# A change to a kernel

A Trainium2 kernel in raw Bass. Each change is traced through the code before it is run; then its result is given, and at the end why.

## The inputs

From the reference program:

~~~python
D_MODEL = 1024
BATCH = 1
SEQ = 256
DEPTH = 4
N_MIXERS = 3
PLE_DIM = 256
D_FF = 2816
EPS = 1e-6
HG_HEADS = 8
HG_DK = D_MODEL // HG_HEADS
HG_DV = D_MODEL // HG_HEADS
HG_CHUNK = 64
ML_HEADS = 4
ML_DQK = D_MODEL // 2 // ML_HEADS
ML_DV = D_MODEL // ML_HEADS
ML_CHUNK = 64
ML_GATE_CAP = 15.0
SW_HEADS = 16
SW_KV_HEADS = 4
SW_GROUP = SW_HEADS // SW_KV_HEADS
SW_HD = 64
WINDOW = 128
SW_BLOCK = 128
N_A = (DEPTH + 2) // 3
N_B = (DEPTH + 1) // 3
N_C = DEPTH // 3
DEPTH_2 = 1
HEAD_DIM = 64
BRANCH_WIDTH = D_MODEL // 2
A_GROUPS = ((128, 1), (512, 4), (2048, 16))
A_HEADS = BRANCH_WIDTH // HEAD_DIM
B_HEADS = BRANCH_WIDTH // HEAD_DIM
B_KV_HEADS = B_HEADS // 4
M_HEADS = 4
M_HEAD_DIM = BRANCH_WIDTH // M_HEADS
N_MEM = 256
GRID_W = 64
ROPE_THETA = 10000.0
Q_BLOCK = 128
NORM_EPS = 1e-6
NEG_INF = -1e30
N_BRANCHES = 3
A_QKV = 3 * len(A_GROUPS) * A_HEADS * HEAD_DIM
B_Q = B_HEADS * HEAD_DIM
B_KV = B_KV_HEADS * HEAD_DIM
M_Q = M_HEADS * M_HEAD_DIM
def setup_inputs(seed=0):
    out = dict(first_inputs(seed))
    for name, value in second_inputs(seed + 1).items():
        if name != "x":
            out[name + "_2"] = value
    return out
def setup_inputs(seed=0):
    import zlib
    import numpy as np
    out = dict(_drawn_inputs(seed))
    spreads = {}
    factors = {'hg_g_norm': 3.362,
     'ml_norm': 6.156,
     'sw_q_norm': 8.0,
     'sw_k_norm': 8.0,
     'sw_sinks': 117.573,
     'b_merge_2': 3.172,
     'q_norm_2': 3.883,
     'k_norm_2': 14.668,
     'g_mem_2': 9.524,
     'w_br_a_2': 3.67,
     'g_post_2': 5.481}
    for name, (base, spread) in spreads.items():
        noise = np.random.default_rng([zlib.crc32(name.encode()), seed]).standard_normal(out[name].shape)
        drawn = base * np.exp(spread * noise) if base else spread * noise
        out[name] = __import__('jax').numpy.asarray(drawn.astype(out[name].dtype))
    for name, factor in factors.items():
        out[name] = (out[name] * factor).astype(out[name].dtype)
    return out
~~~

## The kernel

This version passes the check below. Parts that the changes do not touch are left out, as marked.

~~~python
from contextlib import ExitStack
import numpy as np
import concourse.bass as bass
# ... lines 4 to 9 stand in the diff
AX_X = mybir.AxisListType.X
P = 128
T = 256
TB = T // P
D_MODEL = 1024
KC = D_MODEL // P
D_FF = 2816
# ... lines 17 to 33 left out
M_HEADS = 4
RES = 4
BRANCHES = (1, 2, 0)
UNIT = 2048
RAW = 4
SPLIT = 3
BANKS = 4
# ... lines 41 to 47 stand in the diff
    "hg": dict(units=20, banks=20, norms=1, resid=KC, hg=1),
    "ml": dict(units=16, banks=16, norms=1, resid=KC, ml=1),
    "sw": dict(units=10, banks=10, norms=1, resid=KC, sw=1),
    "second": dict(units=55, banks=49, norms=1, resid=KC, second=1),
}
PHASES = [(k, l) for l in range(DEPTH) for k in ("ffn", ("hg", "ml", "sw")[l % 3], "ffn", "ple")]
PHASES.append(("second", 0))
def starts(phases):
    done, out = {}, []
    for kind, _ in phases:
# ... lines 58 to 76 left out
def weight_units(inputs, phases):
    a = {k: np.asarray(v) for k, v in inputs.items()}
    ffn = 0
    for kind, layer in phases:
        if kind == "ffn":
            gu, down = a["w_ffn_gu"][layer, ffn % 2], a["w_ffn_down"][layer, ffn % 2]
            ffn += 1
            def up(j):
                return columns_unit(gu, np.concatenate([span(P * j, P), span(D_FF + P * j, P)]))
            for j in range(HCH):
                yield up(j)
# ... lines 88 to 90 left out
        elif kind == "ple":
# ... lines 92 to 94 left out
        elif kind == "hg":
            w = a["hg_w_in"][layer // 3]
            for part in (1, 0, 2, 3):
                for u in range(4):
                    yield columns_unit(w, span(part * D_MODEL + 256 * u))
# ... lines 100 to 117 left out
def second_units(a):
# ... lines 119 to 135 left out
    for half in range(2):
        for part in range(3):
            for g in range(A_GROUPS):
                yield columns_unit(w, span(part * gh + g * 512 + 256 * half))
# ... lines 140 to 192 left out
    mantissa, exponent = np.frexp(v)
# ... lines 194 to 267 left out
def build(nc, phases, x_t, p_t, mem_t, weights, smalls_d, post_rows, c_common, c_levels, c_swa, c_second, out):
    begin = starts(phases)
    NU = begin[-1]["units"]
    with ExitStack() as ctx:
# ... lines 272 to 276 left out
        w_hi = sb("w_hi", [P, SPLIT, UNIT], F32R)
        w_lo = sb("w_lo", [P, SPLIT, UNIT], F32R)
        x = sb("x", [P, KC, T])
        left_parts = sb("left", [P, KC, 2, T], F32R)
        right_parts = sb("right", [P, KC, 2, T], F32R)
        left = (left_parts[:, :, 0], left_parts[:, :, 1], left_parts)
        right = (right_parts[:, :, 0], right_parts[:, :, 1], right_parts)
# ... lines 284 to 286 left out
        rstd = sb("rstd", [P, T])
# ... lines 288 to 295 left out
        ps = ctx.enter_context(nc.psum_tensor("ps", [P, 8, 512], F32))
# ... lines 297 to 310 left out
        weights_hi = sem("weights_hi")
        weights_split = sem("weights_split")
        weights_used = sem("weights_used")
        bank_read = sem("bank_read")
# ... lines 315 to 324 left out
        small_parts = sem("small_parts")
# ... lines 326 to 339 left out
        idle_operand = sem("idle_operand")
# ... lines 341 to 348 left out
        nphase = len(phases)
        def at(i, what):
            return begin[i].get(what, 0)
        def rcols(i):
            return sum(k not in ("ffn", "ple") for k, _ in phases[:i])
        def operands(i):
            trades = min(sum(k == "ple" for k, _ in phases[:i]), DEPTH - 1)
# ... lines 356 to 361 left out
            if j < MO_HIDDEN:
                return operands(i)[1][2][:, j if j < 4 else j + 2]
            return hidden[:, j - MO_HIDDEN]
        def both(parts):
            return parts.rearrange("p a t -> p (a t)")
        def up_bank(i, j):
            order = (2, 0, 1, 3)
# ... lines 369 to 376 stand in the diff
        def arrival(i):
            if i > 0 and phases[i - 1][0] == "ffn":
                return [c for u in LATE for c in (2 * u, 2 * u + 1)]
            return list(range(KC))
        def acc_pair(i, u, part):
            b = acc_bank(i, 2 * u)
            return ps[:, b:b + 2, part * T:(part + 1) * T]
        def norm_bank(i):
            return bank(at(i, "banks") + 3) if phases[i][0] == "ple" else ps[:, 7, :]
        def next_gain(i):
            kind, layer = phases[i]
            if kind == "second":
                return S_GPRE
            place = {"hg": 1, "ml": 1, "sw": 1, "ple": 3}.get(kind)
            if place is None:
                place = 2 if i > 0 and phases[i - 1][0] in ("hg", "ml", "sw") else 0
# ... lines 393 to 395 left out
        FFN_T = [chunks(UNIT + T + 2 * T * i, 2) for i in range(2)]
        FFN_SMALL = chunks(UNIT + 5 * T, 2)
# ... lines 398 to 460 left out
        def head_half(h):
            return slice((h % 2) * HD, (h % 2 + 1) * HD)
        def quad_groups(Q, K, V, pairs, window):
            out = []
            for quad in range(pairs):
                for n in range(TB):
                    k0 = P if window and n == 0 else 0
                    g = dict(slots=4, width=256, k0=k0, scale=HD ** -0.5, scores=[], values=[], quad=quad, n=n)
                    for hh in range(4):
                        r, slot = head_half(hh), (hh % 2) * 2 + hh // 2
                        c = 2 * quad + hh // 2
                        kv = 2 * (quad // 2) + hh % 2
                        keys = slice(0, T - k0)
# ... lines 474 to 532 left out
        def _(sp):
# ... lines 534 to 542 left out
            with sp.Fori(1, rounds) as it:
                for i in range(RAW):
                    sp.wait_ge(weights_split, RAW * it + (i + 1 - RAW))
                    sp.dma_start(raw[:, i, :], weights[RAW * it + i]).then_inc(raw_full[i], 16)
            for n in range(rounds * RAW, NU):
                sp.wait_ge(weights_split, n + 1 - RAW)
                sp.dma_start(raw[:, n % RAW, :], weights[n]).then_inc(raw_full[n % RAW], 16)
            for part in range(4):
                sp.wait_ge(out_ready, part + 1)
# ... lines 552 to 555 left out
        def _(pool):
# ... lines 557 to 571 left out
            for i, (kind, layer) in enumerate(phases):
                if kind == "ple":
# ... lines 574 to 578 left out
                elif kind == "second":
                    pool.wait_ge(p_loaded, 16 * at(i, "ple"))
# ... lines 581 to 586 left out
        def _(pe):
            def passes(w, a, k, wc, ac, w_first):
                for wp, ap in ((w_hi, a[0]), (w_lo, a[0]), (w_hi, a[1])):
                    weight = wp[:, w, wc]
                    act = ap[:, k, ac]
                    yield (weight, act) if w_first else (act, weight)
            def project(n, e, a, operand_ready=None, by=1, ring=BANKS, besides={}, order=range(KC)):
                pe.wait_ge(weights_split, n + 1)
                pe.wait_ge(bank_read, e + 1 + BANKS - ring)
                for place, k in enumerate(order):
# ... lines 597 to 600 left out
                    for half in range(2):
                        wc = slice(k * 256 + half * P, k * 256 + (half + 1) * P)
                        for j, (l, r) in enumerate(passes(n % SPLIT, a, k, wc, slice(0, T), True)):
                            last = nc.tensor.matmul(bank(e, ring)[:, half * T:(half + 1) * T], l, r,
                                                    start=(place == 0 and j == 0 and half == 0),
                                                    stop=(place == KC - 1 and j == 2), skip_group_check=True)
                last.then_inc(weights_used, 1)
            def project_tokens(n, e, a, ring=BANKS, besides={}, operand_ready=None, second_bank=None, first_block=None):
                pe.wait_ge(weights_split, n + 1)
                pe.wait_ge(bank_read, e + 1 + BANKS - ring)
                for b in range(TB):
                    for k in range(KC):
# ... lines 613 to 616 left out
                        wc = slice(k * 256, (k + 1) * 256)
                        for j, (l, r) in enumerate(passes(n % SPLIT, a, k, wc, slice(b * P, (b + 1) * P), False)):
# ... lines 619 to 623 left out
                last.then_inc(weights_used, 1)
            def rows(n, a, slot, first, last_unit, cleared=None, finished=None):
                pe.wait_ge(weights_split, n + 1)
                for c in range(KC):
                    if cleared and c % 2 == 0:
                        pe.wait_ge(cleared[0], cleared[1] + cleared[2] * (c // 2))
                    for k in range(2):
                        wc = slice(k * D_MODEL + c * P, k * D_MODEL + (c + 1) * P)
                        for j, (l, r) in enumerate(passes(n % SPLIT, a, slot + k, wc, slice(0, T), True)):
                            last = nc.tensor.matmul(ps[:, 4 + c // 2, (c % 2) * T:(c % 2 + 1) * T], l, r,
                                                    start=(first and k == 0 and j == 0 and c % 2 == 0),
                                                    stop=(last_unit and k == 1 and j == 2), skip_group_check=True)
                    if finished and c % 2 and c < KC - 1:
                        last.then_inc(finished, 1)
                last.then_inc(weights_used, 1)
            def norm_sums(i):
                if i == 0:
                    pe.wait_ge(consts_loaded, 16)
                if phases[i][0] == "ple":
                    pe.wait_ge(bank_read, at(i, "banks") + 4)
                pe.wait_ge(square_sum, i + 1)
                if phases[i + 1:i + 2] == [("second", 0)]:
# ... lines 646 to 648 left out
                if phases[i][0] == "second":
# ... lines 650 to 653 left out
            def token_columns(i):
                pe.wait_ge(rstd_ready, i + 1)
                for b in range(TB):
                    last = nc.tensor.matmul(norm_bank(i)[:, 256 + b:257 + b], rstd[0:1, b * P:(b + 1) * P],
                                            ones[0:1, 0:1], start=True, stop=True)
                last.then_inc(rcol_sums, 1)
            def ffn(i):
                n0, e0, h0 = at(i, "units"), at(i, "banks"), at(i, "hidden")
                x0 = KC * i
                def up(j, operand_ready=None, parts=False):
                    w, e = (n0 + j) % SPLIT, e0 + j
                    pe.wait_ge(*((first_split, 1) if parts else (weights_split, n0 + j + 1)))
                    pe.wait_ge(bank_read, e + 1)
                    for k in range(KC):
                        if parts and k == KC // 2:
                            pe.wait_ge(weights_split, n0 + j + 1)
                        if operand_ready:
# ... lines 671 to 697 stand in the diff
                def into(c, w, wc, j, start, folded):
                    o = ps[:, acc_bank(i, c), :]
                    a = hidden_parts(i, j)
                    if not folded:
                        nc.tensor.matmul(o, w_hi[:, w, wc], both(a), start=start, stop=False, skip_group_check=True)
                        return nc.tensor.matmul(o[:, T:2 * T], w_lo[:, w, wc], a[:, 0], start=False, stop=True,
                                                skip_group_check=True)
                    nc.tensor.matmul(o[:, 0:T], w_hi[:, w, wc], a[:, 0], start=False, stop=False, skip_group_check=True)
                    nc.tensor.matmul(o[:, 0:T], w_lo[:, w, wc], a[:, 0], start=False, stop=False, skip_group_check=True)
                    return nc.tensor.matmul(o[:, 0:T], w_hi[:, w, wc], a[:, 1], start=False, stop=True,
                                            skip_group_check=True)
                def first_down():
                    n = n0 + HCH
                    pe.wait_ge(weights_split, n + 1)
                    pe.wait_ge(hidden_ready, h0 + 2)
                    for c in sorted(range(KC), key=last_up):
                        pe.wait_ge(bank_read, e0 + last_up(c) + 5)
                        for k in range(2):
                            wc = slice(k * D_MODEL + c * P, k * D_MODEL + (c + 1) * P)
                            last = into(c, n % SPLIT, wc, k, start=(k == 0), folded=False)
                    last.then_inc(weights_used, 1)
                def down(d):
# ... lines 720 to 722 left out
                    pe.wait_ge(weights_split, n + 1)
                    pe.wait_ge(hidden_ready, h0 + r0 // P + 4)
                    if folded:
                        pe.wait_ge(acc_folded, 2 * at(i, "acc") + d + 3 - STEPS)
                    for c in range(c0 // P, c0 // P + 4):
                        for k in range(4):
                            wc = slice(k * 512 + c % 4 * P, k * 512 + (c % 4 + 1) * P)
                            last = into(c, n % SPLIT, wc, r0 // P + k, start=False, folded=folded)
# ... lines 731 to 738 stand in the diff
                next_up(2)
                pe.wait_ge(rstd_ready, i + 1)
                for j in range(3, HCH):
                    next_up(j)
                first_down()
                for d in range(1, STEPS):
                    down(d)
            def ple(i):
                n0, e0, x0 = at(i, "units"), at(i, "banks"), KC * i
                pe.wait_ge(p_ready, at(i, "ple") + 1)
                rows(n0, MO, 4, True, True, cleared=(x_updated, x0 + 1, 1))
                pe.wait_ge(x_updated, x0 + KC - 1)
                project(n0 + 1, e0, XG, (xg_ready, x0), besides={6: lambda: norm_sums(i)}, order=arrival(i))
                project(n0 + 2, e0 + 1, XG)
                project(n0 + 3, e0 + 2, XG)
                pe.wait_ge(rstd_ready, i + 1)
                if phases[i + 1:i + 2] == [("second", 0)]:
                    pe.wait_ge(own[i + 1]["memrs"], 1)
                    project(n0 + 4, e0 + 3, XG)
                    return
                n = n0 + 4
                pe.wait_ge(weights_split, n + 1)
                pe.wait_ge(bank_read, e0 + 4)
                for half in range(2):
                    if half:
                        pe.wait_ge(bank_read, e0 + 2 + 5)
                    for k in range(KC):
                        wc = slice(k * 256 + half * P, k * 256 + (half + 1) * P)
                        for j, (l, r) in enumerate(passes(n % SPLIT, XG, k, wc, slice(0, T), True)):
                            last = nc.tensor.matmul(bank(e0 + 3 - half)[:, half * T:(half + 1) * T], l, r,
                                                    start=(k == 0 and j == 0), stop=(k == KC - 1 and j == 2),
                                                    skip_group_check=True)
                    last.then_inc(weights_used if half else ple_half, 1)
            def mixer_head(i):
                n0, e0 = at(i, "units"), at(i, "banks")
                project(n0, e0, XG, (xg_ready, KC * i), order=arrival(i))
                project(n0 + 1, e0 + 1, XG)
                norm_sums(i)
                project(n0 + 2, e0 + 2, XG)
                token_columns(i)
                project(n0 + 3, e0 + 3, XG)
# ... lines 780 to 782 left out
            def w_out_by_halves(i, n, e):
                ready = 4 * rcols(i)
                for part in range(2):
                    for u in range(2):
                        if part == 0:
                            pe.wait_ge(weights_split, n + u + 1)
                            pe.wait_ge(bank_read, e + u + 3)
                        for k in range(4 * part, 4 * part + 4):
                            if u == 0:
                                pe.wait_ge(mo_ready, ready + k // 2 + 1)
                            for half in range(2):
                                wc = slice(k * 256 + half * P, k * 256 + (half + 1) * P)
                                for j, (l, r) in enumerate(passes((n + u) % SPLIT, MO, k, wc, slice(0, T), True)):
                                    last = nc.tensor.matmul(bank(e + u)[:, half * T:(half + 1) * T], l, r,
                                                            start=(k == 0 and j == 0 and half == 0),
                                                            stop=(k == KC - 1 and j == 2), skip_group_check=True)
                        if part == 1:
                            last.then_inc(weights_used, 1)
                for u in range(2, 4):
                    project(n + u, e + u, MO)
            def hg(i):
# ... lines 804 to 806 left out
                for u in range(4, 8):
                    project(n0 + u, e0 + u, XG)
# ... lines 809 to 818 left out
                def level(l):
# ... lines 820 to 824 left out
                    for half in range(2):
                        pe.wait_ge(m["qk"], 2 * l + half + 1)
                        for g in range(8):
                            at_ = (8 * half + g) * P
                            queries = P if w == HD else HD
                            for t in range(P // queries):
                                own_half = slice(at_ + t * HD, at_ + t * HD + queries)
# ... lines 832 to 885 left out
            def ml(i):
# ... lines 887 to 916 left out
                for h in range(ML_HEADS):
                    pe.wait_ge(m["w"], h + 1)
                    w0, w1 = ML_W[:, h, 0:T], ML_W[:, h, T:T + P]
                    for d in range(2):
                        v = ML_V[:, :, h * ML_DV + d * P:h * ML_DV + (d + 1) * P]
                        nc.tensor.matmul(ps[:, h, d * T:(d + 1) * T], v[:, 0], w0, start=True, stop=False,
                                         skip_group_check=True)
                        last = nc.tensor.matmul(ps[:, h, d * T + P:(d + 1) * T], v[:, 1], w1, start=False, stop=True,
                                                skip_group_check=True)
# ... lines 926 to 928 left out
                    nc.tensor.matmul(o[:, P:T], ones, w1, start=False, stop=True,
                                     skip_group_check=True).then_inc(m["den"], 1)
# ... lines 931 to 975 left out
            def attention(g0, groups, bufs):
                PR, PT = bufs
                def scores(g):
                    if g >= len(groups):
                        return
                    G = groups[g]
# ... lines 982 to 984 left out
                    for s in range(G["slots"]):
                        head = grouped_head(2 * G["quad"] + s % 2, s // 2)
                        o = ps[:, first_bank + s // 2, s % 2 * 256 + G["k0"]:(s % 2 + 1) * 256]
                        for j, (slope, distance) in enumerate(sw_bias(head, G["k0"])):
                            nc.tensor.matmul(o, slope, distance, start=(s % 2 == 0 and j == 0), stop=False,
                                             skip_group_check=True)
# ... lines 991 to 996 left out
                def turn(g):
                    G = groups[g]
# ... lines 999 to 1017 left out
            def sw(i):
# ... lines 1019 to 1047 left out
                def w_out_part(u, chunks_):
                    n, e = n0 + 6 + u, e0 + 8 + u
                    if chunks_[0] == 0:
                        pe.wait_ge(weights_split, n + 1)
                        pe.wait_ge(bank_read, e + 1)
                    for k in chunks_:
                        if u == 0:
                            pe.wait_ge(mo_ready, 4 * rcols(i) + k // 2 + 1)
                        for half in range(2):
                            wc = slice(k * 256 + half * P, k * 256 + (half + 1) * P)
# ... lines 1058 to 1061 left out
                    if chunks_[-1] == KC - 1:
                        last.then_inc(weights_used, 1)
# ... lines 1064 to 1076 left out
            def second(i):
# ... lines 1078 to 1090 left out
                project(n0 + 4, e0 + 4, XG, (xg_ready, KC * i))
                project(n0 + 5, e0 + 5, XG)
                project(n0 + 6, e0 + 6, XG)
# ... lines 1094 to 1109 left out
                project(n0 + 7, e0 + 7, XG, besides={3: b_sums})
                project(n0 + 8, e0 + 8, XG)
# ... lines 1112 to 1115 left out
                for half in range(2):
# ... lines 1117 to 1122 left out
                    for u in range(9):
                        n, e = n0 + u0 + u, e0 + u0 + u
                        if u < 6:
                            project(n, e, XG, ring=2, besides={2: b_rotations} if u + half == 0 else {})
                        else:
                            project_tokens(n, e, XG, ring=2)
# ... lines 1129 to 1135 left out
                for u in range(6):
                    project(n0 + 27 + u, e0 + 27 + u, XG, ring=2)
# ... lines 1138 to 1142 left out
                for br in range(3):
                    for u in range(4):
                        if br == 0 and u == 1:
                            pe.wait_ge(bank_read, e0 + 33 + 4)
                        project(n + u, e + u, XG)
# ... lines 1148 to 1153 left out
                def turn_x(u):
                    pe.wait_ge(m["merged"], 9 + u)
                    for c in (2 * u, 2 * u + 1):
                        for r in range(RES):
                            cols = slice(r // 2 * T + c % 2 * P, r // 2 * T + (c % 2 + 1) * P)
                            last = nc.tensor.matmul(ps[head_half(r), 4 + u, cols], token_order(x[:, c])[:, r], ident,
                                                    start=True, stop=True)
                    last.then_inc(m["turned"], 1)
                project_tokens(n, e, XG, operand_ready=m["low"], besides={1: lambda: turn_x(0), 2: lambda: turn_x(1)})
                project_tokens(n + 1, e + 1, XG)
                project_tokens(n + 2, e + 2, XG)
                pe.wait_ge(bank_read, e + 5)
                project_tokens(n + 3, e + 3, XG, second_bank=e % BANKS, first_block=m["block"])
                turn_x(2)
                turn_x(3)
# ... lines 1169 to 1174 stand in the diff
        @block.scalar
        def _(act):
            def high(m):
                if m >= NU:
                    return
                act.wait_ge(raw_full[m % RAW], 16 * (m // RAW + 1))
                if m >= SPLIT:
                    act.wait_ge(weights_used, m + 1 - SPLIT)
                nc.scalar.copy(w_hi[:, m % SPLIT, :], raw[:, m % RAW, :]).then_inc(weights_hi, 1)
            def norm(i, early, besides=None):
                if phases[i][0] == "second":
# ... lines 1186 to 1196 left out
                nc.scalar.activation(rstd[:], sums, ACT.Ln, bias=EPSB, scale=1.0 / D_MODEL).then_inc(act_chain, 1)
                chain[0] += 1
                act.wait_ge(act_chain, chain[0])
                nc.scalar.activation(rstd[:], rstd[:], ACT.Exp, scale=-0.5).then_inc(rstd_ready, 1)
# ... lines 1201 to 1203 left out
            def link(ins):
                chain[0] += 1
                ins.then_inc(act_chain, 1)
                act.wait_ge(act_chain, chain[0])
            def ffn(i):
                n0, e0, h0 = at(i, "units"), at(i, "banks"), at(i, "hidden")
# ... lines 1210 to 1216 stand in the diff
                norm(i, n0 + SPLIT, first_small)
                for j in range(HCH):
                    if 1 < j < HCH - 1:
                        small(j)
                    if j:
                        high(n0 + j + SPLIT)
                    gate = FFN_T[j % 2][:, 0]
# ... lines 1224 to 1228 left out
                    nc.scalar.copy(hidden_parts(i, j)[:, 0], FFN_H[:, j % 2]).then_inc(hidden_hi, 1)
                for d in range(STEPS):
                    high(n0 + HCH + d + SPLIT)
                    if d == 2 and phases[i + 1][0] == "ple":
                        act.wait_ge(p_loaded, 16 * (at(i, "ple") + 1))
                        nc.scalar.copy(mo_hi[:, 4:6], PLE_P).then_inc(p_hi_ready, 1)
                    if d == 3 and phases[i + 2:i + 3] == [("second", 0)]:
                        act.wait_ge(p_loaded, 16 * (at(i, "ple") + 2))
                        nc.scalar.activation(SE_MSQ, SE_MEM, ACT.Square).then_inc(own[i + 2]["memsq"], 1)
            def ple(i):
# ... lines 1239 to 1243 left out
                to_second = phases[i + 1:i + 2] == [("second", 0)]
# ... lines 1245 to 1258 left out
                def operand_high(part, *chunks_):
                    act.wait_ge(ple_added, 5 * at(i, "ple") + part + 1)
# ... lines 1261 to 1268 left out
                act.wait_ge(ple_scaled, at(i, "ple") + 1)
# ... lines 1270 to 1275 left out
            def gates_out(i, m, unit, e, value, func):
                for u in range(4):
# ... lines 1278 to 1283 left out
                    nc.scalar.copy(mo_hi[:, 2 * u:2 * u + 2], OUT[:, 2 * u:2 * u + 2]).then_inc(mo_high, 1)
# ... lines 1285 to 1288 left out
            def hg(i):
                m = own[i]
                n0, e0 = at(i, "units"), at(i, "banks")
                if phases[i][1] > 0:
# ... lines 1293 to 1309 left out
                def copy_rectangles(l):
# ... lines 1311 to 1314 left out
                    for n in range(P // (2 * w)):
                        s = slice(2 * w * n, 2 * w * n + w)
                        ins = nc.scalar.copy(HG_AT[s, :, s.stop:s.stop + w], A[s, :, n * w:(n + 1) * w])
# ... lines 1318 to 1332 left out
                def operand(u):
                    act.wait_ge(m["prod"], u + 1)
                    nc.scalar.copy(mo_hi[:, 2 * u:2 * u + 2], OUT[:, 2 * u:2 * u + 2]).then_inc(mo_high, 1)
# ... lines 1336 to 1396 left out
            def group_steps(g0, groups):
                def exps(g):
                    if g >= len(groups):
                        return
                    G = groups[g]
# ... lines 1402 to 1405 left out
                    for s in range(G["slots"]):
                        part = slice(s * G["width"], (s + 1) * G["width"])
# ... lines 1408 to 1411 left out
                def copies(g):
# ... lines 1413 to 1416 left out
                    nc.scalar.copy(SE_PT, ps[:, 5:7, :].rearrange("p b t -> p (b t)")).then_inc(att["pt"], 1)
                return exps, copies
            def attention(g0, groups, bufs):
                PR, PT = bufs
                def exps(g):
                    if g >= len(groups):
                        return
                    G = groups[g]
# ... lines 1425 to 1431 left out
                    for s in range(G["slots"]):
                        part = slice(s * G["width"] + G["k0"], (s + 1) * G["width"])
# ... lines 1434 to 1436 left out
                def copies(g):
                    G = groups[g]
# ... lines 1439 to 1446 left out
                    nc.scalar.copy(dst, src).then_inc(att["pt"], 1)
                return exps, copies
            def sw(i):
# ... lines 1450 to 1467 left out
                def operand(u):
                    act.wait_ge(att["taken"], att_before(i) + 2 * u + 2)
                    nc.scalar.copy(mo_hi[:, 2 * u:2 * u + 2], SW_O[:, 2 * u:2 * u + 2]).then_inc(mo_high, 1)
# ... lines 1471 to 1495 left out
            def second(i):
# ... lines 1497 to 1528 left out
                def fill(br):
                    if br == 2:
                        act.wait_ge(weights_used, n0 + 39)
                    s, c = 4 * (br % 2), 4 * BRANCHES[br]
                    act.wait_ge(m["gated"], 2 * br + 2)
                    nc.scalar.copy(mo_hi[:, s:s + 4], SE_O[:, c:c + 4]).then_inc(m["mhi"], 1)
# ... lines 1535 to 1545 left out
                for br in range(3):
# ... lines 1547 to 1556 left out
                    if br == 2:
                        for u in range(4):
                            act.wait_ge(m["merged"], 8 + u + 1)
                            nc.scalar.copy(xg_hi[:, 2 * u:2 * u + 2], SE_MERGED[:, 2 * u:2 * u + 2]).then_inc(m["high"], 1)
# ... lines 1561 to 1566 left out
                for u in range(3):
                    act.wait_ge(weights_used, n + u + 1)
# ... lines 1569 to 1573 left out
                act.wait_ge(weights_used, n + 4)
# ... lines 1575 to 1578 left out
            nc.scalar.copy(tiny[:, 88:89], EPSB)
            half = UNIT // 2
            act.wait_ge(first_full, 16)
            nc.scalar.copy(w_hi[:, 0, 0:half], raw[:, 0, 0:half]).then_inc(first_hi, 1)
            act.wait_ge(raw_full[0], 16)
            nc.scalar.copy(w_hi[:, 0, half:], raw[:, 0, half:]).then_inc(weights_hi, 1)
            for i in range(1, SPLIT - 1):
                high(i)
            for i, (kind, _) in enumerate(phases):
                mo_hi = operands(i)[1][0]
                {"ffn": ffn, "ple": ple, "hg": hg, "ml": ml, "sw": sw, "second": second}[kind](i)
        @block.vector
        def _(dve):
# ... lines 1592 to 1597 left out
            def low(m):
                if m >= NU:
                    return
                dve.wait_ge(weights_hi, m + 1)
                V.tensor_tensor(w_lo[:, m % SPLIT, :], raw[:, m % RAW, :], w_hi[:, m % SPLIT, :].bitcast(F32),
                                ALU.subtract).then_inc(weights_split, 1)
# ... lines 1604 to 1607 left out
            def sum_chunks(v, out):
                link(V.tensor_tensor(v[:, 0:4], v[:, 0:4], v[:, 4:8], ALU.add))
                link(V.tensor_tensor(v[:, 0:2], v[:, 0:2], v[:, 2:4], ALU.add))
                return V.tensor_tensor(out, v[:, 0], v[:, 1], ALU.add)
# ... lines 1612 to 1646 left out
            def scale(n, e, dst, ring=BANKS):
                dve.wait_ge(weights_used, n + 1)
                V.tensor_tensor(dst, pair(e % ring, True), row(rstd[:], 2), ALU.mult).then_inc(bank_read, 1)
            def scale_tokens(n, e, dst, col, ring=BANKS):
                dve.wait_ge(weights_used, n + 1)
                for b in range(TB):
                    ins = V.tensor_scalar(dst[:, b], pair(e % ring, True)[:, b], rcol[:, col + b:col + b + 1], None,
                                          ALU.mult)
                ins.then_inc(bank_read, 1)
            def columns(i):
                dve.wait_ge(rcol_sums, rcols(i) + 1)
                link(V.tensor_copy(rcol[:, 0:2], norm_bank(i)[:, 256:258]))
            def ffn(i):
# ... lines 1660 to 1666 stand in the diff
                def product(j):
                    dve.wait_ge(silu_ready, h0 + j + 1)
                    V.tensor_tensor(FFN_H[:, j % 2], FFN_T[j % 2][:, 0], FFN_T[j % 2][:, 1], ALU.mult).then_inc(hidden_value, 1)
                def hidden_low(j):
                    parts = hidden_parts(i, j)
                    dve.wait_ge(hidden_hi, h0 + j + 1)
# ... lines 1673 to 1687 left out
                def between(d):
# ... lines 1689 to 1691 left out
                    if d == 3 and phases[i + 1][0] == "ple":
                        dve.wait_ge(p_hi_ready, at(i, "ple") + 1)
                        V.tensor_tensor(mo_lo[:, 4:6], PLE_P, mo_hi[:, 4:6].bitcast(F32), ALU.subtract).then_inc(p_ready, 1)
                    if d == 4 and phases[i + 2:i + 3] == [("second", 0)]:
                        dve.wait_ge(own[i + 2]["memsq"], 1)
                        sum_chunks(SE_MSQ, SE_MSUM).then_inc(own[i + 2]["memsum"], 1)
                def add(u, part):
                    two = x[:, 2 * u:2 * u + 2]
                    return V.scalar_tensor_tensor(two, acc_pair(i, u, part), 0.5, two, ALU.mult, ALU.add)
                def fold_small(u):
                    dve.wait_ge(weights_used, n0 + HCH + STEPS - 3 + (u == 0))
                    add(u, 1)
                    add(u + 1, 1).then_inc(acc_folded, 1)
# ... lines 1705 to 1709 left out
                for place, u in enumerate(LATE):
                    if u == 0:
                        dve.wait_ge(acc_ready, at(i, "acc") + 1)
                    else:
                        dve.wait_ge(weights_used, n0 + HCH + STEPS - (u != 1))
                    if place == 0:
                        dve.wait_ge(acc_folded, 2 * at(i, "acc") + 2)
                    link(add(u, 0))
# ... lines 1718 to 1721 left out
            def ple(i):
                n0, e0 = at(i, "units"), at(i, "banks")
                to_second = phases[i + 1:i + 2] == [("second", 0)]
                norm(i, n0 + SPLIT, (lambda: memory_operand(i, 0, 4)) if to_second else None)
                gate0 = 5 * at(i, "ple")
                def gated(u):
# ... lines 1728 to 1730 left out
                    return V.tensor_tensor(x[:, 2 * u:2 * u + 2], x[:, 2 * u:2 * u + 2], two, ALU.add)
                def gated_half(half):
# ... lines 1733 to 1735 left out
                    V.tensor_tensor(x[:, c], x[:, c], PLE_T[:, c], ALU.add).then_inc(ple_added, 1)
# ... lines 1737 to 1763 left out
                dve.wait_ge(ple_half, at(i, "ple") + 1)
                V.tensor_tensor(PLE_T[:, 6], pair(e0 + 3)[:, 0], rstd[:], ALU.mult).then_inc(ple_scaled, 1)
# ... lines 1766 to 1768 left out
                dve.wait_ge(weights_used, n0 + 5)
                V.tensor_tensor(PLE_T[:, 7], pair(e0 + 2)[:, 1], rstd[:], ALU.mult).then_inc(bank_read, 1)
# ... lines 1771 to 1774 left out
            def memory_operand(i, c0, n):
                ready = own[i + 1]
                if c0 == 0:
                    dve.wait_ge(p_loaded, 16 * (at(i, "ple") + 2))
                    dve.wait_ge(weights_used, at(i, "units") + 1)
# ... lines 1780 to 1802 left out
            def residual(i, unit, e, banks_on=0):
                for u in range(4):
                    dve.wait_ge(weights_used, unit + u + 1)
                    two = x[:, 2 * u:2 * u + 2]
                    V.tensor_tensor(two, two, pair(e + u + banks_on), ALU.add).then_inc(bank_read, 1)
# ... lines 1808 to 1810 left out
            def lower_bounds(i, layer):
# ... lines 1812 to 1825 left out
                part = e[:, KC:KC * (layer + 1)]
# ... lines 1827 to 1836 left out
            def hg(i):
# ... lines 1838 to 1864 left out
                def grow(l):
                    w = LEVELS[l]
                    for half in range(2):
                        part = slice(1024 * half, 1024 * (half + 1))
# ... lines 1869 to 1961 left out
            def ml(i):
# ... lines 1963 to 2018 left out
                for p in range(2):
                    two = slice(2 * p, 2 * p + 2)
                    dve.wait_ge(m["sums"], p + 1)
                    V.scalar_tensor_tensor(ML_GUARD[:, two], pair(6 + p, True), 1.0 / ML_DV, ML_DEN[:, two], ALU.mult,
                                           ALU.add).then_inc(m["nrm"], 1)
# ... lines 2024 to 2066 left out
            def attention(g0, groups, bufs, out):
                PR = bufs[0]
                def logits(g):
                    if g >= len(groups):
                        return
                    G = groups[g]
# ... lines 2073 to 2086 left out
                def probs(g):
                    G = groups[g]
# ... lines 2089 to 2155 left out
            def second(i):
# ... lines 2157 to 2164 left out
                for u in range(2):
                    dve.wait_ge(weights_used, n0 + u + 1)
# ... lines 2167 to 2190 left out
                def rope(r, src, dst):
# ... lines 2192 to 2194 left out
                    V.tensor_tensor(dst, dst, SE_Z, ALU.add).then_inc(m["roped"], 1)
# ... lines 2196 to 2201 left out
                def rope_rest(p):
# ... lines 2203 to 2206 left out
                    V.tensor_tensor(v, v, Z[p], ALU.add).then_inc(m["roped"], 1)
                def place(G):
                    cs, n = (slice(4 + 2 * G["quad"], 6 + 2 * G["quad"]), 2) if "quad" in G else (slice(8, 12), 4)
                    return SE_O[:, cs, G["n"] * P:(G["n"] + 1) * P], slice(0, P), n
                def place_a(half):
                    return lambda G: (SE_O[:, 2 * half + G["hp"]:2 * half + G["hp"] + 1, G["n"] * P:(G["n"] + 1) * P],
                                      slice(0, P), 1)
# ... lines 2214 to 2271 left out
                for br in range(3):
# ... lines 2273 to 2281 left out
                    for u in range(4):
                        t, two = SE_GATES[:, 2 * u:2 * u + 2], SE_MERGED[:, 2 * u:2 * u + 2]
                        dve.wait_ge(m["merge"], 4 * br + u + 1)
                        dve.wait_ge(*((m["rows"], 3 * br + u + 1) if u < 3 else (weights_used, n + 6)))
                        if br == 0:
                            V.tensor_tensor(two, t, pair(4 + u, True), ALU.mult).then_inc(m["merged"], 1)
                        else:
                            link(V.tensor_tensor(t, t, pair(4 + u, True), ALU.mult))
                            V.tensor_tensor(two, two, t, ALU.add).then_inc(m["merged"], 1)
# ... lines 2291 to 2298 left out
                for u in range(3):
                    cols = slice(256 * u, 256 * (u + 1))
# ... lines 2301 to 2307 left out
                V.tensor_reduce(SE_YR, SE_YSUM, AX_X, ALU.add).then_inc(m["fin"], 1)
                V.tensor_tensor(SE_Y[:, 1, 768:1024], pair(e)[:, 1], SE_POST[:, 768:1024], ALU.mult).then_inc(bank_read, 1)
                dve.wait_ge(m["frs"], 1)
                link(V.reciprocal(SE_YR, SE_YR))
                dve.wait_ge(bank_read, e + 3 + 5)
                for half in range(2):
                    dve.wait_ge(m["turned"], 2 * half + 2)
                    for b in range(TB):
# ... lines 2316 to 2322 stand in the diff
            dve.wait_ge(first_hi, 1)
            V.tensor_tensor(w_lo[:, 0, 0:half], raw[:, 0, 0:half], w_hi[:, 0, 0:half].bitcast(F32),
                            ALU.subtract).then_inc(first_split, 1)
            dve.wait_ge(x_loaded, 32)
            next_operand(-1, 0, 4)
            dve.wait_ge(weights_hi, 1)
            V.tensor_tensor(w_lo[:, 0, half:], raw[:, 0, half:], w_hi[:, 0, half:].bitcast(F32),
                            ALU.subtract).then_inc(weights_split, 1)
# ... lines 2331 to 2334 left out
            for i, (kind, _) in enumerate(phases):
                mo_hi, mo_lo, _ = operands(i)[1]
                {"ffn": ffn, "ple": ple, "hg": hg, "ml": ml, "sw": sw, "second": second}[kind](i)
            if phases[-1][0] != "second":
# ... lines 2339 to 2357 left out
~~~

## The check

Each version is built for the chip and then run in the instruction-level simulator with its race detector on. The run must end, and the outputs must be finite and agree with the reference within bounds. A version can fail by a data race, a semaphore race, a deadlock, NaN or inf, wrong values, a read of memory that it has not written, or a refusal by the build. The simulator fills memory that was never written with NaN and refuses most reads of bytes that still belong to an earlier tile.

## Change 1, to the kernel above

~~~diff
--- before.py
+++ after.py
@@ -4,6 +4,7 @@
 from concourse import mybir
 F32 = mybir.dt.float32
 F32R = mybir.dt.float32r
+BF16 = mybir.dt.bfloat16
 U8 = mybir.dt.uint8
 ALU = mybir.AluOpType
 ACT = mybir.ActivationFunctionType
@@ -41,7 +42,8 @@
 MO_HIDDEN = 6
 HIDDEN_AT = 4352
 LATE = (2, 3, 0, 1)
-IDLE_STEPS = 12
+IDLE_STEPS = 5
+IDLE_FORMS = 8
 KINDS = {
     "ffn": dict(units=HCH + STEPS, banks=HCH, norms=1, resid=KC, hidden=HCH, acc=1),
     "ple": dict(units=5, banks=4, norms=1, resid=KC, ple=1),
@@ -369,8 +371,8 @@
             if i > 0 and phases[i - 1][0] == "ple":
                 order = (0, 1, 2, 3) if at(i, "banks") % BANKS == 0 else (1, 0, 2, 3)
             return 2 * order[j % 4]
-        def up_pair(i, j):
-            return ps[:, up_bank(i, j):up_bank(i, j) + 2, :]
+        def pair_of_bank(b):
+            return ps[:, b, :].rearrange("p (c t) -> p c t", c=2)
         def acc_bank(i, c):
             first = 4 if phases[i + 1][0] == "ple" else at(i + 1, "banks") % BANKS
             return (c - 4 + first) % 8
@@ -671,27 +673,13 @@
                             pe.wait_ge(operand_ready, x0 + k + 1)
                         for half in range(2):
                             wc = slice(k * 256 + half * P, k * 256 + (half + 1) * P)
-                            o = ps[:, up_bank(i, j) + half, :]
-                            nc.tensor.matmul(o, w_hi[:, w, wc], both(XG[2][:, k]), start=(k == 0), stop=False,
-                                             skip_group_check=True)
-                            last = nc.tensor.matmul(o[:, T:2 * T], w_lo[:, w, wc], XG[0][:, k, :], start=False,
-                                                    stop=(k == KC - 1), skip_group_check=True)
-                    last.then_inc(weights_used, 1)
-                def up_in_rows(j):
-                    w, e = (n0 + j) % SPLIT, e0 + j
-                    pe.wait_ge(weights_hi, n0 + j + 1)
-                    pe.wait_ge(bank_read, e + 1)
-                    for k in range(KC):
-                        for half in range(2):
-                            wc = slice(k * 256 + half * P, k * 256 + (half + 1) * P)
-                            nc.tensor.matmul(ps[:, up_bank(i, j) + half, :], w_hi[:, w, wc], both(XG[2][:, k]),
-                                             start=(k == 0), stop=False, skip_group_check=True)
-                    pe.wait_ge(weights_split, n0 + j + 1)
-                    for k in range(KC):
-                        for half in range(2):
-                            wc = slice(k * 256 + half * P, k * 256 + (half + 1) * P)
-                            last = nc.tensor.matmul(ps[:, up_bank(i, j) + half, T:2 * T], w_lo[:, w, wc], XG[0][:, k, :],
-                                                    start=False, stop=(k == KC - 1), skip_group_check=True)
+                            for part, (wp, ap) in enumerate(((w_hi, XG[0]), (w_lo, XG[0]), (w_hi, XG[1]))):
+                                for r in (0, 1):
+                                    rows_ = head_half(r)
+                                    last = nc.tensor.matmul(ps[:, up_bank(i, j) + r, half * T:(half + 1) * T],
+                                                            wp[rows_, w, wc], ap[rows_, k, :],
+                                                            start=(k == 0 and half == 0 and part == 0),
+                                                            stop=(k == KC - 1 and part == 2), skip_group_check=True)
                     last.then_inc(weights_used, 1)
                 def last_up(c):
                     return max(j for j in range(HCH) if acc_bank(i, c) // 2 == up_bank(i, j) // 2)
@@ -731,8 +719,7 @@
                         if d == STEPS - 1 and c == 1:
                             last.then_inc(acc_ready, 1)
                     last.then_inc(weights_used, 1)
-                behind_mixer = i > 0 and phases[i - 1][0] != "ple"
-                next_up = up if behind_mixer else up_in_rows
+                next_up = up
                 up(0, xg_ready, parts=(i == 0))
                 next_up(1)
                 norm_sums(i)
@@ -1169,6 +1156,14 @@
             pe.wait_ge(idle_operand, 1)
             for _ in range(IDLE_STEPS):
                 nc.tensor.matmul(ps[:, 7, 0:T], rstd[:, 0:P], rstd[:], start=True, stop=True)
+            quiet = right_parts[:, 0]
+            for j in range(IDLE_FORMS):
+                nc.tensor.matmul(ps[:, 6 + j % 2, :], quiet[:, 0, 0:P], both(quiet), start=True, stop=True)
+            for j in range(IDLE_FORMS):
+                nc.tensor.matmul(ps[:, 6 + j % 2, 0:P], quiet[:, 0, 0:P], quiet[:, 0, 0:P], start=True, stop=True)
+            short = rstd[:].bitcast(BF16)
+            for j in range(IDLE_FORMS):
+                nc.tensor.matmul(ps[:, 6 + j % 2, 0:T], short[:, 0:P], short[:, 0:T], start=True, stop=True)
             for i, (kind, _) in enumerate(phases):
                 XG, MO = operands(i)
                 {"ffn": ffn, "ple": ple, "hg": hg, "ml": ml, "sw": sw, "second": second}[kind](i)
@@ -1210,7 +1205,7 @@
                 def small(j):
                     act.wait_ge(weights_used, n0 + j + 1)
                     act.wait_ge(bank_read, e0 + j + 4)
-                    nc.scalar.copy(FFN_SMALL, up_pair(i, j)[:, :, T:2 * T]).then_inc(small_parts, 1)
+                    nc.scalar.copy(FFN_SMALL, pair_of_bank(up_bank(i, j) + 1)).then_inc(small_parts, 1)
                 def first_small():
                     small(0)
                     small(1)
@@ -1660,7 +1655,7 @@
                 n0, e0, h0 = at(i, "units"), at(i, "banks"), at(i, "hidden")
                 def fold(j):
                     dve.wait_ge(small_parts, h0 + j + 1)
-                    V.tensor_tensor(FFN_T[j % 2], up_pair(i, j)[:, :, 0:T], FFN_SMALL, ALU.add).then_inc(bank_read, 1)
+                    V.tensor_tensor(FFN_T[j % 2], pair_of_bank(up_bank(i, j)), FFN_SMALL, ALU.add).then_inc(bank_read, 1)
                 def scaled(j):
                     dve.wait_ge(bank_read, e0 + j + 5)
                     V.tensor_tensor(FFN_T[j % 2], FFN_T[j % 2], row(rstd[:], 2), ALU.mult).then_inc(up_scaled, 1)
@@ -2316,7 +2311,8 @@
                         y = SE_Y[:, b, 512 * half:512 * (half + 1)].rearrange("p (u f) -> p u f", u=2)
                         turned = ps[:, 4 + 2 * half:6 + 2 * half, b * T:(b + 1) * T]
                         V.scalar_tensor_tensor(y, y, SE_YR[:, b:b + 1], turned, ALU.mult, ALU.add).then_inc(out_ready, 1)
-            V.memset(rstd[:], 0.0).then_inc(idle_operand, 1)
+            V.memset(rstd[:], 0.0)
+            V.memset(right_parts[:, 0].bitcast(F32), 0.0).then_inc(idle_operand, 1)
             V.memset(eps[:], EPS).then_inc(eps_ready, 1)
             V.memset(rcol[:], 0.0).then_inc(bank_read, 4)
             half = UNIT // 2
~~~

### Trace

1. Hunks in order.
 - `BF16` is a new name.
 - `IDLE_STEPS` goes from 12 to 5, and `IDLE_FORMS = 8` is new.
 - `up_pair` becomes `pair_of_bank(b)`, one bank viewed as [P, 2, 256].
 - `up` now issues six 64-row matmuls per (k, half), into banks `up_bank` and `up_bank + 1`.
 - `up_in_rows` is removed, with its wait on `weights_hi`, and so is `behind_mixer`; `next_up = up`.
 - The PE prologue adds 24 matmuls into banks 6 and 7, reading `right_parts[:, 0]` and `rstd` as bf16.
 - ACT `small` copies bank `up_bank + 1`.
 - DVE `fold` reads bank `up_bank`.
 - The DVE prologue clears `right_parts[:, 0]`, and `idle_operand` moves to that memset.

2. Arithmetic of `up`. The old form put the gate in bank b and the up half in b+1, with w_hi·a0 in columns 0:T and the small terms in T:2T. The new form puts `half*T:(half + 1)*T` of bank b + r under contraction rows `head_half(r)`. `head_half(0)` is 0:HD and `head_half(1)` is HD:2·HD; the PE code already uses them as partition halves, with HD 64. Each r accumulates three products: w_hi·a0, w_lo·a0, w_hi·a1. The old code summed the same three, because `both(XG[2][:, k])` carried a0 and a1. Bank b plus bank b+1 is then the full contraction over 128 rows, gate at c = 0 and up at c = 1. `FFN_T[j % 2]`, [P, 2, T], receives exactly that, with `[:, 0]` still the gate.

3. Written bits. Does half 1 start dirty? For each r, `start` holds only at k=0, half=0, part=0. The Trainium skill's PSUM page says this clears the bits of the whole 2 KiB bank in the quadrants written; the output covers 128 partitions, so all four. At k=0, half=0, part 1 adds onto columns 0:256. At k=0, half=1, part 0 has start False and finds clear bits on 256:512, so it overwrites; part 1 adds. At k=4 everything adds. At k=7, part 2 stops. No later start hits the bank within the unit, since r=0 and r=1 have separate banks. The sums survive.

4. Row tiles. The same page warns that different row tiles may not write one bank at once. The loop alternates r=0 → bank b, r=1 → bank b+1; no r=1 matmul touches b. Across units, j=0 in the first ffn uses banks 4,5, j=1 uses 0,1, j=2 uses 2,3 and j=3 uses 6,7. Only j=4 returns to 4,5, behind `pe.wait_ge(bank_read, e + 1)`, after fold(0). `norm_sums` uses bank 7, and `pe.wait_ge(rstd_ready, i + 1)` precedes j=3. `first_down` waits `bank_read >= e0 + last_up(c) + 5`, so the full-row matmuls into those banks follow the fold. The warning is satisfied.

5. Operand legality: `wp[rows_, w, wc]` is [64, 128], `ap[rows_, k, :]` is [64, 256], both starting at partition 0 or both at 64, F32R as before. Output width is 256 fp32, half a bank. The starts agree with a legal row tile.

6. Readers. `small(j)` waits `weights_used` n0+j+1, incremented by the last matmul (r=1, half=1, k=7). MATMULs complete in program order by the TensorE page, so bank b is finished too. `small` also waits `bank_read` e0+j+4: with 4 initial counts that is fold(j-1), so FFN_SMALL is free. For j=0 that is 4+e0; for j=1, 5+e0. `fold(j)` waits `small_parts` h0+j+1, then increments `bank_read`; that increment therefore covers ACT's read of b+1 and DVE's read of b. DVE takes one PSUM operand, FFN_SMALL being the second. Shapes are [P, 2, 256] on all sides.

7. Does removing `up_in_rows` lose an order or make a cycle? `low(m)` waits `weights_hi >= m + 1` before `weights_split`, so the split wait includes the hi copy. The removed function issued no increment between its two waits; `weights_used` still comes once, at the end. Delaying the hi products until the split therefore starves nobody. With `parts`, k=0..3 use columns 0:1024, exactly the `first_hi`/`first_split` half, and k=4 waits `weights_split`. No printed line still calls `up_pair` or `up_in_rows`; other omitted lines cannot be checked.

8. Idle operands. Who writes `quiet` before the read? `V.memset(right_parts[:, 0].bitcast(F32), 0.0)` covers [P, 2, T], then increments `idle_operand`; the PE waits 1. The `rstd` memset has lost its own increment. DVE is strict FIFO, and the Vector page says the next operation does not normally start until the pipe empties, but a same-engine read can see stale tails. Here the signal is the completion of a later memset on the same engine, by which time the earlier one is finished. `add(u, 1)` followed by `add(u + 1, 1).then_inc(acc_folded, 1)` relies on the same order. Both memsets have zero inputs and start at partition 0.

9. Idle shapes: `both(quiet)` is [P, 512], one bank of output; the second form is 128 wide. `short` is the 1024 bytes per partition of rstd as 512 bf16, cut to 128 and 256, accumulated in fp32 PSUM. All bytes are zero, so no NaN. Banks 6 and 7 are next written by PE itself, and nothing reads the idle output.

10. Later writers of those bytes. ACT writes `rstd` only after sums that PE issues after the idle matmuls. `right_parts[:, 0]` raises a question: does `next_operand(-1, 0, 4)` write it while PE idles? That DVE call has no printed wait on PE. It would race if phase 0's XG were `right`. `operands(0)` has trades = 0, but its returned pair is in omitted lines. Should the untraded order be left as XG and right as MO, the first writer is `hidden_parts(0, 0)`, whose ACT copy follows `weights_used` of up(0), later than the idle matmuls in PE order. The name order left, right points that way without proving it.

11. Build rules: an F32R operand cleared through an F32 view, and a bitcast that changes element size, are the new forms. The Trainium skill does not say that either is refused; zero is exact in any format.

12. Weighing: the arithmetic, bits, banks and semaphores close on printed lines. The riskiest new access is PE's read of `right_parts[:, 0]` against the first operand writes; its start closes at `idle_operand`, its end depends on the omitted `operands`. A refusal of a bitcast is a smaller risk. The forecast is a pass, with a data race as the leading alternative.

Verdict before the run: it passes the check (chance of passing: 80 in 100).

### Result

The version passed the check. It also gave the right result on a Trainium2 chip.

## Why change 1 passed

A near version was refused by the build:

~~~text
AssertionError: memset: ap has dtype dt.float32r, which MEMSET cannot write (the compiler back end fails NEFF generation with NCC_IXCG864, an ISA check); memset a float32 bitcast of the access pattern instead, ap.bitcast(dt.float32), which fills it with the constant's float32 bits (a float32r matmul truncates the low 12 mantissa bits of whatever the tile holds)
  line 2348, in kernel: build(nc, PHASES, *args)
  line 1585, in build: @block.vector
  line 2315, in _: V.memset(right_parts[:, 0], 0.0).then_inc(idle_operand, 1)
~~~

From that version to this one:

~~~diff
--- before.py
+++ after.py
@@ -2313,5 +2313,5 @@
                         V.scalar_tensor_tensor(y, y, SE_YR[:, b:b + 1], turned, ALU.mult, ALU.add).then_inc(out_ready, 1)
             V.memset(rstd[:], 0.0)
-            V.memset(right_parts[:, 0], 0.0).then_inc(idle_operand, 1)
+            V.memset(right_parts[:, 0].bitcast(F32), 0.0).then_inc(idle_operand, 1)
             V.memset(eps[:], EPS).then_inc(eps_ready, 1)
             V.memset(rcol[:], 0.0).then_inc(bank_read, 4)
~~~

The clear of the new idle operand could most easily have broken. `right_parts` is declared `F32R`, and PE now reads it through `quiet = right_parts[:, 0]` before any phase runs, so something must write it. The line `V.memset(right_parts[:, 0].bitcast(F32), 0.0).then_inc(idle_operand, 1)` does so, and PE waits `pe.wait_ge(idle_operand, 1)`.

The near version differs only by lacking `.bitcast(F32)`. Its message gives the rule that decides the case: MEMSET cannot write float32r, and a float32 bitcast must be cleared instead. The rule comes from the message. The low 12 mantissa bits that a float32r matmul truncates are zero here.

The row-tile split of `up` is the other risk. The PSUM page warns of two row tiles in one bank, but `up_bank(i, j) + r` gives each row half its own bank. `start=(k == 0 and half == 0 and part == 0)` clears each bank once per unit, so columns 256 to 511 are overwritten at half 1 and then accumulated. `small` and `fold` read banks b+1 and b after `weights_used`. The run on the chip gave the right result.

The trace in hindsight. The forecast was right. Steps 3, 4 and 6 carried the forecast: one clear per bank, one row half per bank, and both readers behind the last matmul. Step 11 saw the float32 view, but as a possible refusal; the message shows that the view avoids one, and its doubt is settled. Step 8 leans on the same form elsewhere in the code and on the completion of the later memset, which PE's wait on `idle_operand` shows. Step 10 rested on the left-out `operands`, guessing from names that `right` is MO first; the pass leaves no sign of the feared race. Step 7 left other uses of the removed names open; the build settles that.

To carry over. When a change adds a memset of a float32r tile, check that it writes through a float32 bitcast.
